# A change to a kernel

A Trainium2 kernel in raw Bass. Each change is traced through the code before it is run; then its result is given, and at the end why.

## The inputs

From the reference program:

~~~python
D_MODEL = 1024
BATCH = 1
SEQ = 1024
DEPTH = 1
DEC_BATCH = 8
DEC_SEQ = 8
PAST_LEN = 1024
PAGE_SIZE = 128
HG_HEADS = 4
HG_DK = 128
HG_DV = 128
HG_KW = HG_HEADS * HG_DK
HG_WIDTH = HG_HEADS * HG_DV
HG_CHUNK = 32
FOX_HEADS = 8
FOX_DH = 64
FOX_WIDTH = FOX_HEADS * FOX_DH
Q_BLOCK = 128
D_FF = 4 * D_MODEL
N_BRANCH = 2
N_MOD = 6
RMS_EPS = 1e-6
SPLIT_SIZES = (HG_KW, HG_KW, HG_WIDTH, HG_WIDTH, FOX_WIDTH, FOX_WIDTH, FOX_WIDTH, FOX_HEADS, N_BRANCH * D_MODEL)
IN_COLS = sum(SPLIT_SIZES)
SPLIT_IDX = [int(i) for i in np.cumsum(SPLIT_SIZES)[:-1]]
kernel_name = "hybrid_hgrn2_fox_adaln_step"
_drawn_inputs = setup_inputs
def setup_inputs(seed: int = 0) -> dict:
    key = jax.random.key(seed)
    ks = jax.random.split(key, 32)
    f32 = jnp.float32
    def nrm(k, shape, scale):
        return jax.random.normal(k, shape, f32) * scale
    n_pages = PAST_LEN // PAGE_SIZE
    n_used = DEC_BATCH * n_pages
    n_phys = n_used + max(1, n_used // 4)
    page_table = jax.random.permutation(ks[0], n_phys)[:n_used].reshape(DEC_BATCH, n_pages).astype(jnp.int32)
    return {
        'x_prompt': nrm(ks[1], (BATCH, SEQ, D_MODEL), 1.0),
        'x_sample': nrm(ks[2], (DEC_BATCH, DEC_SEQ, D_MODEL), 1.0),
        'c_prompt': nrm(ks[3], (BATCH, D_MODEL), 1.0),
        'c_sample': nrm(ks[4], (DEC_BATCH, D_MODEL), 1.0),
        'cache_k': nrm(ks[5], (DEPTH, n_phys, PAGE_SIZE, FOX_HEADS, FOX_DH), 1.0),
        'cache_v': nrm(ks[6], (DEPTH, n_phys, PAGE_SIZE, FOX_HEADS, FOX_DH), 1.0),
        'cache_logf': jax.nn.log_sigmoid(2.0 + nrm(ks[7], (DEPTH, n_phys, PAGE_SIZE, FOX_HEADS), 1.0)),
        'state_hgrn': nrm(ks[8], (DEPTH, DEC_BATCH, HG_HEADS, HG_DK, HG_DV), 0.5),
        'page_table': page_table,
        'ada_w': nrm(ks[9], (DEPTH, D_MODEL, N_MOD * D_MODEL), 0.5 * D_MODEL ** -0.5),
        'ada_b': nrm(ks[10], (DEPTH, N_MOD * D_MODEL), 0.02),
        'norm_mix_pre': 1.0 + nrm(ks[11], (DEPTH, D_MODEL), 0.02),
        'norm_mix_post': 1.0 + nrm(ks[12], (DEPTH, D_MODEL), 0.02),
        'norm_mlp_pre': 1.0 + nrm(ks[13], (DEPTH, D_MODEL), 0.02),
        'norm_mlp_post': 1.0 + nrm(ks[14], (DEPTH, D_MODEL), 0.02),
        'w_in': nrm(ks[15], (DEPTH, D_MODEL, IN_COLS), D_MODEL ** -0.5),
        'hgrn_lower_bounds': nrm(ks[16], (DEPTH + 1, HG_KW), 0.1),
        'hgrn_onorm': 1.0 + nrm(ks[17], (DEPTH, HG_DV), 0.02),
        'fox_b_f': 2.0 + nrm(ks[18], (DEPTH, FOX_HEADS), 0.1),
        'w_br_h': nrm(ks[19], (DEPTH, HG_WIDTH, D_MODEL), HG_WIDTH ** -0.5),
        'w_br_f': nrm(ks[20], (DEPTH, FOX_WIDTH, D_MODEL), FOX_WIDTH ** -0.5),
        'w_out': nrm(ks[21], (DEPTH, D_MODEL, D_MODEL), D_MODEL ** -0.5),
        'w_mlp_up': nrm(ks[22], (DEPTH, D_MODEL, D_FF), D_MODEL ** -0.5),
        'w_mlp_down': nrm(ks[23], (DEPTH, D_FF, D_MODEL), D_FF ** -0.5),
    }
def setup_inputs(seed=0):
    import zlib
    import numpy as np
    out = dict(_drawn_inputs(seed))
    spreads = {}
    factors = {'norm_mix_pre': 2.936,
     'norm_mix_post': 62.491,
     'norm_mlp_pre': 80.337,
     'norm_mlp_post': 113.319,
     'hgrn_onorm': 23.368,
     'cache_v': 2.953,
     'cache_logf': 64.0,
     'cache_k': 3.017}
    for name, (base, spread) in spreads.items():
        noise = np.random.default_rng([zlib.crc32(name.encode()), seed]).standard_normal(out[name].shape)
        drawn = base * np.exp(spread * noise) if base else spread * noise
        out[name] = __import__('jax').numpy.asarray(drawn.astype(out[name].dtype))
    for name, factor in factors.items():
        out[name] = (out[name] * factor).astype(out[name].dtype)
    return out
~~~

## The kernel

This version passes the check below. Parts that the changes do not touch are left out, as marked.

~~~python
from contextlib import ExitStack
import concourse.bass as bass
from concourse import mybir
F32 = mybir.dt.float32
F32R = mybir.dt.float32r
BF16 = mybir.dt.bfloat16
I32 = mybir.dt.int32
ALU = mybir.AluOpType
ACT = mybir.ActivationFunctionType
AX = mybir.AxisListType.X
P = 128
NEG = -1e30
EPS = 1e-6
HG_CHUNK = 32
def build_layer(nc, x_prompt, x_sample, c_prompt, c_sample, cache_k, cache_v, cache_logf, state_hgrn, page_table,
                ada_w, ada_b, norm_mix_pre, norm_mix_post, norm_mlp_pre, norm_mlp_post, w_in, hgrn_lower_bounds,
                hgrn_onorm, fox_b_f, w_br_h, w_br_f, w_out, w_mlp_up, w_mlp_down,
                y_prompt, y_sample, k_prompt, v_prompt, logf_prompt, s_prompt, k_sample, v_sample, logf_sample,
                s_sample):
    _, L, D = x_prompt.shape
    NB, LS, _ = x_sample.shape
    TS = NB * LS
    T = L + TS
    KD = D // P
    NT = L // P
    _, NPHYS, PAGE, FH, DH = cache_k.shape
    NPG = page_table.shape[1]
    PAST = NPG * PAGE
    HH, DK, DV = state_hgrn.shape[2:]
    HW, FW = HH * DK, FH * DH
    FF = w_mlp_up.shape[2]
    NM = ada_w.shape[2] // P
    NC = 1 + NB
    G = FW // P
    CP = P // HG_CHUNK
    NCH = L // HG_CHUNK
    NM1 = 2 * KD
    MB = 512
    NMB = FF // MB
    UT = MB // P
    assert (L, D, TS, PAGE, DK, DV, DH, KD, G, HH) == (1024, 1024, 64, P, P, P, 64, 8, 4, 4)
    O_HQ, O_HF, O_HI, O_HG = 0, HW, 2 * HW, 3 * HW
    O_FQ, O_FK, O_FV = 4 * HW, 4 * HW + FW, 4 * HW + 2 * FW
    O_FF = O_FV + FW
    O_MG = O_FF + FH
# ... lines 46 to 48 left out
    NV = V_L1 + HH
    U_FF, U_FOX, U_HG = 0, 1, 1 + 3 * G
    U_MG = U_HG + 4 * HH
    U_OUT = U_MG + 2 * KD
    U_MLP = U_OUT + KD
# ... lines 54 to 66 left out
    ck_v = cache_k[0].rearrange("g p h d -> g p (h d)")
    cv_v = cache_v[0].rearrange("g p h d -> g p (h d)")
    cl_v = cache_logf[0]
    x1_dram = nc.dram_tensor("x1_scratch", [P, KD, T], F32, kind="Internal").ap()
    with ExitStack() as ctx:
        def sb(name, shape, dt=F32):
            return ctx.enter_context(nc.sbuf_tensor(name, shape, dt))
        def sem(name):
            return ctx.enter_context(nc.semaphore(name))
# ... lines 76 to 78 left out
        ident = sb("ident", [P, P])
# ... lines 80 to 91 left out
        reset = sb("reset", [P, T])
# ... lines 93 to 107 left out
        v_new, k_new_tok = new_tok[0:TS, :], new_tok[TS:2 * TS, :]
        nmax, sums, rinv = sb("nmax", [P, 2]), sb("sums", [P, 16]), sb("rinv", [P, 2])
        pages = sb("pages", [1, NB * NPG], I32)
        with nc.sbuf_tensor("mix", [P, G + HH, T], F32) as mix:
            pass
        u_hi, u_lo = sb("u_hi", [P, UT, T], F32R), sb("u_lo", [P, UT, T], F32R)
        WORK = 15360
        work = sb("work", [P, WORK])
        def cut(at, *shape, rows=P):
            n = 1
            for s in shape:
                n *= s
            assert at + n <= WORK
            v = work[0:rows, at:at + n]
            if len(shape) == 2:
                v = v.rearrange("p (a b) -> p a b", b=shape[1])
            if len(shape) == 3:
                v = v.rearrange("p (a b c) -> p a b c", b=shape[1], c=shape[2])
            return v
        psum = ctx.enter_context(nc.psum_tensor("psum", [P, 8 * 512], F32))
        def bank(i, a=0, b=512, rows=P):
            return psum[0:rows, 512 * i + a:512 * i + b]
        SIDE = (T - 512) // 2
        PIECES = [(0, SIDE), (SIDE, SIDE + 512), (SIDE + 512, T)]
        def acc(slot):
            return psum[:, 1536 * slot + 512 - SIDE:1536 * slot + 512 - SIDE + T]
# ... lines 134 to 137 left out
        vecs_landed, pages_landed, past_logf_landed, x_landed, xs_landed = map(
            sem, ("vecs_landed", "pages_landed", "past_logf_landed", "x_landed", "xs_landed"))
        consts_ready, dve_consts_ready = sem("consts_ready"), sem("dve_consts_ready")
        ada_landed = [sem(f"ada_landed{i}") for i in range(3)]
        ada_used, vecs_tr, vecs_copied, c_ready, mod_ready, mod_done = map(
            sem, ("ada_used", "vecs_tr", "vecs_copied", "c_ready", "mod_ready", "mod_done"))
        x_sumsq, x_ms, x_rstd, x_scaled, h_tr, h_raw, h_split = map(
            sem, ("x_sumsq", "x_ms", "x_rstd", "x_scaled", "h_tr", "h_raw", "h_split"))
# ... lines 146 to 152 left out
        sk_landed, sv_landed, sq_ready, sk_tr, sk_copied_dve, sk_copied_act, ss_ready, smax_ready, sexp_ready = map(
            sem, ("sk_landed", "sv_landed", "sq_ready", "sk_tr", "sk_copied_dve", "sk_copied_act", "ss_ready",
                  "smax_ready", "sexp_ready"))
        sp_ready, sp_tr, spt_ready, spv_done, so_copied, s_scores_done = map(
            sem, ("sp_ready", "sp_tr", "spt_ready", "spv_done", "so_copied", "s_scores_done"))
        sig_ready, f_ready, g_ready, b_ready, eb_ready, hg_ops, hv_tr, hv_copied, hkd_tr, hkd_copied = map(
            sem, ("sig_ready", "f_ready", "g_ready", "b_ready", "eb_ready", "hg_ops", "hv_tr", "hv_copied", "hkd_tr",
                  "hkd_copied"))
# ... lines 161 to 180 left out
        order = ("pe", "act", "dve", "pool")
        passed = {e: sem(f"waits_passed_{e}") for e in order + ("sp",)}
        def past_waits(eng, me):
            eng.sem_inc(passed[me], 1)
        def phase_end(eng, me, k, wait=True):
            eng.drain().then_inc(done_of[me], 1)
            if not wait:
                return
            for o in order:
                if o != me:
                    eng.wait_ge(done_of[o], k)
        def split_hi(act, n, slot, landed):
            act.wait_ge(raw_landed[slot], landed)
            if not (isinstance(n, int) and n < 2):
                act.wait_ge(unit_done, n - 1)
            nc.scalar.activation(w_hi[:, slot, :], w_raw[:, slot, :], ACT.Copy).then_inc(w_hi_ready, 1)
        def split_lo(dve, n, slot):
            dve.wait_ge(w_hi_ready, n + 1)
            nc.vector.tensor_sub(w_lo[:, slot, :], w_raw[:, slot, :], w_hi[:, slot, :].bitcast(F32))\
                .then_inc(w_lo_ready, 1)
        def number(base, per, it, j):
            return base + j + per * it, (base + j) % 2, 16 * ((base + j) // 2 + 1) + 16 * (per // 2) * it
        def project(pe, n, slot, acc_no=None, acc_slot=None, acc_free=False, parts_ready=None):
            acc_no, acc_slot = (n, slot) if acc_no is None else (acc_no, acc_slot)
            hi, lo = h_hi, h_lo
# ... lines 206 to 221 left out
        xs_tile = cut(12288, 1024, rows=TS)
        h_tmp = [cut(13312, 512), cut(13824, 512)]
        junk = cut(14336, 1024)
        mix_tail = mix[:, :, :].rearrange("p a b -> p (a b)")[:, NT * 1024:]
        vec_rows, c_rows = cut(13312, P, rows=NV), cut(13312 + P, P, rows=NC * KD)
        xall = mix[:, :, :].rearrange("p a b -> p (a b)")[:, 0:NT * 1024].rearrange("p (t n) -> p t n", n=1024)
        past_lf = mix_tail.rearrange("p (g b h) -> p g b h", b=NB, h=FH)
# ... lines 229 to 240 left out
        sK, sKT, sV = cut(0, NPG, FW), cut(4096, G, PAST), cut(8192, NPG, FW)
        sP = cut(12288, PAST + TS, rows=TS)
        sPT = cut(13376, NPG + 1, TS)
        sQ_room = cut(13376 + 576, G * (TS + 2 * LS))
        sQ = sQ_room[:, 0:G * TS].rearrange("p (g c) -> p g c", c=TS)
        sQ_own = sQ_room.rearrange("p (g c) -> p g c", c=TS + 2 * LS)
        sPick = cut(13376 + 896, TS, rows=TS)
        sNeg = cut(13376 + 960, TS // 2, rows=TS).bitcast(BF16)
        hK, hF, hE, hN, hQ, hV, hS = (cut(T * i, T) for i in range(7))
        hg_at = 7 * T
        hB = cut(hg_at, T)
        v_by_chunk = hV[:, 0:2 * CP * P].rearrange("p (i c v) -> p i c v", c=CP, v=P)
# ... lines 253 to 278 left out
        BR_BANK = (6, 7, 6, 6, 7, 6)
        SUM_BANK = {1: 6, 2: 7, 3: 6}
        def by_batch(ap):
            return ap.rearrange("p (b l) -> p b l", l=LS)
        def per_batch(v, d):
            return v[:, d, 1:NC].unsqueeze(2).broadcast_to([P, NB, LS])
        block = ctx.enter_context(nc.Block())
        @block.sync
        def _(sp):
            def rows(at, n, src):
                sp.dma_start(vec_rows[at:at + n, :], src).then_inc(vecs_landed, 16)
# ... lines 290 to 306 left out
            def load(n, slot, src, width=P):
                if not (isinstance(n, int) and n < 2):
                    sp.wait_ge(w_lo_ready, n - 1)
                    if not isinstance(n, int):
                        past_waits(sp, "sp")
                sp.dma_start(w_raw[:, slot, :].rearrange("p (k n) -> p k n", n=width), src)\
                    .then_inc(raw_landed[slot], 16)
            load(U_FF, 0, w_in_v[:, :, O_FF:O_FF + P])
            for g in range(G):
                for j, off in enumerate((O_FK, O_FV, O_FQ)):
                    n, slot, _ = number(U_FOX, 0, 0, 3 * g + j)
                    load(n, slot, w_in_v[:, :, off + P * g:off + P * g + P])
            def load_heads(first, last):
                for i in range(first, last):
                    h, off = i // 4, (O_HF, O_HQ, O_HI, O_HG)[i % 4]
                    load(U_HG + i, (U_HG + i) % 2, w_in_v[:, :, off + P * h:off + P * h + P])
            def load_pages(page, dst, src, landed):
                for g in range(NPG):
                    sp.dma_start(dst[:, g, :], src[bass.ds(page[g], 1), :, :].rearrange("a p n -> p (a n)"))\
                        .then_inc(landed, 16)
            def page_numbers(b):
                return [sp.value_load(pages[0:1, bass.ds(b * NPG + g, 1)], min_val=0, max_val=NPHYS - 1)
                        for g in range(NPG)]
            load_heads(0, 2)
            sp.wait_ge(pages_landed, 16)
            page = page_numbers(0)
            for e in order:
                sp.wait_ge(done_of[e], 3)
            load_pages(page, sK, ck_v, sk_landed)
            load_pages(page, sV, cv_v, sv_landed)
            with sp.Fori(1, NB) as b:
                page = page_numbers(b)
                sp.wait_ge(sk_tr, 8 * b)
                past_waits(sp, "sp")
                load_pages(page, sK, ck_v, sk_landed)
                sp.wait_ge(spv_done, b)
                past_waits(sp, "sp")
                load_pages(page, sV, cv_v, sv_landed)
            load_heads(2, 4 * HH)
            with sp.Fori(0, KD // 2) as it:
                for dd in range(2):
                    for j in range(2):
# ... lines 349 to 361 left out
            for d in range(KD):
                sp.wait_ge(fin_copied, d + 1)
                sp.dma_start(yp_v[:, :, P * d:P * d + P], out_tok[d % 2][:, 0:NT, :]).then_inc(fin_stored[d % 2], 16)
                sp.dma_start(ys_v[:, P * d:P * d + P], out_tok[d % 2][0:TS, NT, :]).then_inc(fin_stored[d % 2], 16)
            for i in range(2):
                sp.wait_ge(fin_stored[i], 16 * KD)
        @block.gpsimd
        def _(pool):
# ... lines 370 to 385 left out
            pool.affine_select(out=causal_neg[:, :], in_=causal_neg[:, :], compare_op=ALU.is_ge, fill=NEG, base=0,
                               pattern=[[-1, P]], channel_multiplier=1)
            def keep(ap, base, pattern, mul, fill):
                pool.affine_select(out=ap, in_=ap, compare_op=ALU.is_ge, fill=fill, base=base, pattern=pattern,
                                   channel_multiplier=mul)
            def chunks_only(ap, n, c):
                v = ap.rearrange("p (a b) -> p a b", b=c)
                keep(ap, 0, [[1, n]], -1, 0.0)
                pool.drain()
                keep(v, 0, [[-c, n // c], [0, c]], 1, 0.0)
                pool.drain()
# ... lines 397 to 411 left out
            pool.drain().then_inc(consts_ready, 1)
            pool.dma_start(pages[:, :], page_table.rearrange("(a b) g -> a (b g)", a=1)).then_inc(pages_landed, 16)
            pool.wait_ge(x_ms, 1)
            nc.gpsimd.tensor_tensor(stat[:, :], stat[:, :], half[:, :], ALU.pow).then_inc(x_rstd, 1)
            pool.wait_ge(pages_landed, 16)
            with pool.Fori(0, NB) as b:
                for g in range(NPG):
                    page = pool.value_load(pages[0:1, bass.ds(b * NPG + g, 1)], min_val=0, max_val=NPHYS - 1)
                    pool.dma_start(past_lf[:, g, bass.ds(b, 1), :].rearrange("p a h -> p (a h)"), cl_v[bass.ds(page, 1), :, :].rearrange("a p h -> p (a h)"))\
                        .then_inc(past_logf_landed, 16)
            phase_end(pool, "pool", 1)
            phase_end(pool, "pool", 2)
            pool.memset(scan_ones, 1.0).then_inc(ones_set, 1)
            pool.wait_ge(lf_ready, 1)
            for b in range(NB):
                pool.dma_start(d_past[FH * b:FH * b + FH, PAST:PAST + LS], lf_T[:, L + LS * b:L + LS * b + LS])\
                    .then_inc(lf_new_moved, 16)
# ... lines 429 to 435 left out
                    pool.wait_ge(tok_copied, 6 * g + 6)
                    pool.dma_start(kp_v[:, :, bass.ds(g * P, P)], f_ktok).then_inc(kv_stored, 16)
                    pool.dma_start(vp_v[:, :, bass.ds(g * P, P)], f_vtok).then_inc(kv_stored, 16)
            pool.dma_start(k_sample[0].rearrange("b l h d -> (b l) (h d)"), k_new_tok[:, :]).then_inc(stored, 16)
            pool.dma_start(v_sample[0].rearrange("b l h d -> (b l) (h d)"), v_new[:, :]).then_inc(stored, 16)
            pool.wait_ge(kv_stored, 32 * G)
            pool.wait_ge(lf_out_copied, 1)
# ... lines 443 to 460 left out
            with pool.Fori(0, HH) as h:
                pool.dma_start(s_states, state_hgrn[0, :, bass.ds(h, 1), :, :].rearrange("b a k v -> k b (a v)"))\
                    .then_inc(s0_landed, 16)
                pool.wait_ge(hv_tr, h + 1)
                past_waits(pool, "pool")
                pool.memset(hV[:, 0:2 * CP * P], 0.0)
                pool.drain()
# ... lines 468 to 488 left out
            def load_br(d, slot):
                v = br_raw[slot].rearrange("p (k n) -> p k n", n=P)
                pool.dma_start(v[:, 0:HH, :], w_bh_v[:, :, bass.ds(d * P, P)]).then_inc(br_landed[slot], 16)
                pool.dma_start(v[:, HH:HH + G, :], w_bf_v[:, :, bass.ds(d * P, P)]).then_inc(br_landed[slot], 16)
# ... lines 493 to 506 left out
            def rstd(k):
                pool.wait_ge(ms_ready, k)
                nc.gpsimd.tensor_tensor(stat[:, :], stat[:, :], half[:, :], ALU.pow).then_inc(rstd_ready, 1)
# ... lines 510 to 527 left out
            def load_x1(d):
                pool.dma_start(x1b[d % 2], x1_dram[:, d, :]).then_inc(x1_back[d % 2], 16)
# ... lines 530 to 535 left out
        def _(act):
            copy, ACTIVATE = nc.scalar.copy, nc.scalar.activation
            def hi(base, per, it, j):
                n, slot, landed = number(base, per, it, j)
                split_hi(act, n, slot, landed)
# ... lines 541 to 543 left out
            act.wait_ge(vecs_tr, 1)
            ACTIVATE(vec[:, :], bank(6, 0, NV), ACT.Copy).then_inc(vecs_copied, 1)
            ACTIVATE(c_act[:, :], bank(7, 0, NC * KD), ACT.Silu).then_inc(c_ready, 1)
            act.wait_ge(x_landed, 16 * NT)
            act.wait_ge(xs_landed, 16)
# ... lines 549 to 551 left out
                act.drain()
            ACTIVATE(junk[0:TS, :], xs_tile, ACT.Square, accum_out=stat[0:TS, NT:NT + 1])
            act.drain().then_inc(x_sumsq, 1)
            act.wait_ge(mod_done, 1)
            ACTIVATE(lb[:, :], lb_diff[:, :], ACT.Sigmoid)
            ACTIVATE(omlb[:, :], lb_diff[:, :], ACT.Sigmoid, scale=-1.0)
            phase_end(act, "act", 1)
            split_hi(act, 0, 0, 16)
            split_hi(act, 1, 1, 16)
            for i in range(2 * KD):
# ... lines 562 to 566 left out
                act.drain()
                ACTIVATE(h_hi[:, d, 512 * half_no:512 * half_no + 512], h_tmp[i % 2], ACT.Copy).then_inc(h_raw, 1)
            phase_end(act, "act", 2)
            act.wait_ge(unit_done, 1)
# ... lines 571 to 612 left out
            def odd_keys(b):
                for i in range(4):
                    act.wait_ge(sk_tr, 8 * b + (2 * i + 2))
                    ACTIVATE(sKT[:, i, 512:1024], bank(5), ACT.Copy).then_inc(sk_copied_act, 1)
            def sample(b, last=False):
                act.wait_ge(smax_ready, b + 1)
                ACTIVATE(sP, psum[0:TS, 0:PAST + TS], ACT.Exp, bias=nmax[0:TS, 0:1], accum_out=sums[0:TS, 0:1])
                act.drain().then_inc(sexp_ready, 1)
                if not last:
                    odd_keys(b + 1)
# ... lines 623 to 677 left out
            def norm_rows(k):
                act.wait_ge(rb_ready, k)
                ACTIVATE(rb, psum[:, 0:T], ACT.Copy).then_inc(rb_copied, 1)
# ... lines 681 to 693 left out
            def squares(d):
                act.wait_ge(down_free, KD * (NMB - 1) + d + 3)
                if d >= 2:
                    act.wait_ge(fin_summed, d - 1)
                ACTIVATE(relu[d % 2], yT[:, d, :], ACT.Square).then_inc(fin_sq, 1)
# ... lines 699 to 735 left out
        def _(dve):
            v = nc.vector
            def lo(base, per, it, j):
                n, slot, _ = number(base, per, it, j)
                split_lo(dve, n, slot)
# ... lines 741 to 758 left out
            def times_norm(dst, row, weight, plus_one):
                w = vec[:, weight:weight + KD].unsqueeze(2).broadcast_to([P, KD, NC])
                v.scalar_tensor_tensor(dst[:, :, :], mod[:, row * KD:row * KD + KD, :], 1.0 if plus_one else 0.0, w,
                                       ALU.add, ALU.mult)
# ... lines 763 to 799 left out
            with dve.Fori(0, G // 2) as it:
                for gg in range(2):
# ... lines 802 to 813 left out
                    for a in range(18):
# ... lines 815 to 828 left out
                        if o >= 0:
# ... lines 830 to 833 left out
                            v.tensor_scalar(f_otok[:, o % NT, c:c + DH], bank(6 + o % 2, 0, DH),
                                            rinv[:, o % 2:o % 2 + 1], None, ALU.mult).then_inc(o_ready, 1)
                    dve.wait_ge(kv_stored, 32 * g + 32)
            dve.wait_ge(lf_tr, 1)
# ... lines 838 to 845 left out
            def queries(b):
                for i in range(2):
                    v.tensor_copy(sQ_own[64 * i:64 * i + 64, :, LS * i:LS * i + LS],
                                  q_new[64 * i:64 * i + 64, :, bass.ds(b * LS, LS)])
                v.tensor_copy(sPick, neg_pick_s[:, bass.ds(b, 1), :].rearrange("p a c -> p (a c)"))
                v.tensor_copy(sNeg, new_neg[:, bass.ds(b, 1), :].rearrange("p a k -> p (a k)"))
                dve.drain().then_inc(sq_ready, 1)
            def even_keys(b):
                for i in range(4):
                    dve.wait_ge(sk_tr, 8 * b + (2 * i + 1))
                    v.tensor_copy(sKT[:, i, 0:512], bank(4)).then_inc(sk_copied_dve, 1)
            def sample(b, last=False):
                dve.wait_ge(ss_ready, b + 1)
                v.tensor_reduce(nmax[0:TS, 0:1], psum[0:TS, 0:PAST + TS], axis=AX, op=ALU.max, negate=True)\
                    .then_inc(smax_ready, 1)
                if not last:
                    queries(b + 1)
                    even_keys(b + 1)
                dve.wait_ge(sexp_ready, b + 1)
                v.reciprocal(rinv[0:TS, 0:1], sums[0:TS, 0:1])
                dve.drain()
                v.tensor_scalar(sP, sP, rinv[0:TS, 0:1], None, ALU.mult).then_inc(sp_ready, 1)
                dve.wait_ge(sp_tr, b + 1)
                v.tensor_copy(sPT[:, 0:NPG, :].rearrange("p a b -> p (a b)"), bank(3))
                v.tensor_copy(sPT[0:TS, NPG, :], bank(6, 0, TS, rows=TS)).then_inc(spt_ready, 1)
                dve.wait_ge(spv_done, b + 1)
                for i in range(2):
                    copied = v.tensor_copy(
                        mix[64 * i:64 * i + 64, 0:G, bass.ds(b * LS + L, LS)],
                        bank(7, 0, 16 * G)[64 * i:64 * i + 64, :].rearrange("p (g c) -> p g c", c=16)
                        [:, :, LS * i:LS * i + LS])
                copied.then_inc(so_copied, 1)
            queries(0)
            even_keys(0)
            with dve.Fori(0, NB - 1) as b:
                sample(b)
            sample(NB - 1, last=True)
            phase_end(dve, "dve", 4)
            def chunk_ends(ap, c):
                e = ap.rearrange("p (n c) -> p n c", c=c)[:, :, c - 1:c]
                return e.broadcast_to([P, ap.shape[1] // c, c])
            dve.wait_ge(hg_zeroed, 1)
            with dve.Fori(0, HH) as h:
# ... lines 889 to 896 left out
                dve.wait_ge(g_ready, h + 1)
                v.tensor_tensor_scan(hB, reset[:, :], hF, 0.0, ALU.mult, ALU.add).then_inc(b_ready, 1)
                lo(U_HG, 4, h, 3)
                dve.wait_ge(eb_ready, h + 1)
# ... lines 901 to 967 left out
                    def ada_tile(m):
                        dve.wait_ge(ada_used, 8 * it + (NM1 // 4 + 4 * dd + m + 1))
                        at = 8 * it + (NM1 + 4 * dd + m)
                        v.tensor_tensor(mod[:, bass.ds(at, 1), :].rearrange("p a c -> p (a c)"),
                                        bank((6, 7, 7, 7)[m], 0, NC), vec[:, bass.ds(at, 1)].broadcast_to([P, NC]),
                                        ALU.add).then_inc(ada_rest_read, 1)
                    def branch(first):
                        for i in range(first, first + 3):
                            a, b = PIECES[i % 3]
                            dve.wait_ge(br_ready, 6 * d + i + 1)
                            v.tensor_mul(dst[:, a:b] if i < 3 else br_tmp[:, a:b], bank(BR_BANK[i], 0, b - a),
                                         (gate_h if i < 3 else gate_f)[:, a:b]).then_inc(br_read, 1)
# ... lines 980 to 1000 left out
            def mean_square(k):
                b = SUM_BANK[k]
                dve.wait_ge(ss_tr, k)
                v.tensor_scalar(stat[:, 0:NT], bank(b, 0, NT), 1.0 / D, EPS, ALU.mult, ALU.add)
                v.tensor_scalar(stat[0:TS, NT:NT + 1], bank(b, NT, NT + 1, rows=TS), 1.0 / D, EPS, ALU.mult, ALU.add)
                dve.drain().then_inc(ms_ready, 1)
            def scaled(dst, y, m, d):
                v.scalar_tensor_tensor(dst[:, 0:L], y[:, 0:L], m[:, d, 0:1], rb[:, 0:L], ALU.mult, ALU.mult)
                v.tensor_mul(dst[:, L:T], y[:, L:T], rb[:, L:T])
                dve.drain()
                v.tensor_tensor(by_batch(dst[:, L:T]), by_batch(dst[:, L:T]), per_batch(m, d), ALU.mult)
                dve.drain()
# ... lines 1013 to 1039 left out
            def mlp_block(it, last=False):
                for j in range(UT):
                    lo(U_MLP, 2 * UT, it, j + 1)
                    dve.wait_ge(relu_ready, UT * it + j + 1)
                    v.tensor_mul(usq, relu[j % 2], relu[j % 2])
                    dve.drain()
                    dve.wait_ge(u_hi_ready, UT * it + j + 1)
                    v.tensor_sub(u_lo[:, j, :], usq, u_hi[:, j, :].bitcast(F32))
                    dve.drain().then_inc(u_lo_ready, 1)
                for j in range(UT):
                    if not (last and j == UT - 1):
                        lo(U_MLP, 2 * UT, it, UT + j + 1)
# ... lines 1052 to 1063 left out
        def _(pe):
# ... lines 1065 to 1067 left out
            tr(bank(6, 0, NV), vec_rows[:, :], ident[0:NV, 0:NV])
            tr(bank(7, 0, NC * KD), c_rows[:, :], ident[0:NC * KD, 0:NC * KD]).then_inc(vecs_tr, 1)
            tr(bank(4, 0, LS, rows=TS), not_after[:, :, :].rearrange("p h q -> p (h q)"), ident[0:LS, 0:LS])\
                .then_inc(vecs_tr, 1)
            pe.wait_ge(c_ready, 1)
            c_cols = c_act[:, :].rearrange("p (c k) -> p k c", k=KD)
            for i in range(NM1 // 4):
                pe.wait_ge(ada_landed[i % 3], 16 * (i // 3) + 16)
                w = ada_ring[i % 3].rearrange("p (k n) -> p k n", n=512)
                for m in range(4):
                    for k in range(KD):
                        last = mm(bank(5, (4 * i + m) * NC, (4 * i + m) * NC + NC), w[:, k, P * m:P * m + P],
                                  c_cols[:, k, :], start=(k == 0), stop=(k == KD - 1))
                last.then_inc(ada_used, 1)
            pe.drain().then_inc(mod_ready, 1)
            phase_end(pe, "pe", 1)
            for d in range(KD):
                last = tr(bank(2, TS * d, TS * d + TS), xs_tile[:, P * d:P * d + P], ident[0:TS, 0:TS])
# ... lines 1086 to 1095 left out
            with pe.Fori(0, G // 2) as it:
                for gg in range(2):
# ... lines 1098 to 1101 left out
                    pe.wait_ge(acc_read, 6 * it + (U_FOX + 3 * gg + 3))
                    def four(src, dst, first):
                        for t in range(4):
                            last = tr(bank(dst, P * t, P * t + P), src[:, P * (first + t):P * (first + t) + P],
                                      ident[:, :])
                        last.then_inc(tok_tr, 1)
                    four(fvT, 2, 0)
                    four(fvT, 5, 4)
                    tr(bank(6, 0, P, rows=TS), fvT[:, L:T], ident[:, :]).then_inc(tok_tr, 1)
                    four(fkT, 7, 0)
                    pe.wait_ge(tok_copied, 6 * g + 3)
# ... lines 1113 to 1166 left out
                    pe.wait_ge(o_copied, 2 * g + 2)
            pe.wait_ge(past_logf_landed, 16 * NB * NPG)
            for g in range(NPG):
                tr(psum[0:TS, 1536 + P * g:1536 + P * g + P],
# ... lines 1171 to 1178 left out
            def keys(b):
                pe.wait_ge(sk_landed, 16 * NPG * b + 16 * NPG)
                for i in range(8):
                    if i >= 2:
                        pe.wait_ge(*((sk_copied_dve, 4 * b + i // 2), (sk_copied_act, 4 * b + i // 2))[i % 2])
                    for t in range(4):
                        last = tr(bank(4 + i % 2, P * t, P * t + P),
                                  sK[:, 4 * (i % 2) + t, P * (i // 2):P * (i // 2) + P], ident[:, :])
                    last.then_inc(sk_tr, 1)
            def sample(b, last_one=False):
                pe.wait_ge(sk_copied_dve, 4 * b + 4)
                pe.wait_ge(sk_copied_act, 4 * b + 4)
                pe.wait_ge(sq_ready, b + 1)
                new = psum[0:TS, PAST:PAST + TS]
                for c in range(2):
                    for g in range(G):
                        mm(bank(c, rows=TS), sQ[:, g, :], sKT[:, g, 512 * c:512 * c + 512], start=(g == 0), stop=False)
                    mm(bank(c, rows=TS), sPick, d_past[:, 512 * c:512 * c + 512], start=False, stop=True)
                for g in range(G):
                    mm(new, sQ[:, g, :], k_new[:, g, :], start=(g == 0), stop=False)
                mm(new, ident_b[0:TS, 0:TS], sNeg, start=False, stop=False)
                mm(new, sPick, d_past[:, PAST:PAST + LS].unsqueeze(1).broadcast_to([TS, NB, LS]), start=False,
                   stop=True).then_inc(ss_ready, 1)
                if not last_one:
                    keys(b + 1)
                pe.wait_ge(sp_ready, b + 1)
                past_waits(pe, "pe")
                for t in range(NPG):
                    tr(bank(3, TS * t, TS * t + TS), sP[:, P * t:P * t + P], ident[0:TS, 0:TS])
                tr(bank(6, 0, TS, rows=TS), sP[:, PAST:PAST + TS], ident[0:TS, 0:TS]).then_inc(sp_tr, 1)
                pe.wait_ge(spt_ready, b + 1)
                pe.wait_ge(sv_landed, 16 * NPG * b + 16 * NPG)
                for g in range(G):
                    out = bank(7, 16 * g, 16 * g + 16)
                    for t in range(NPG):
                        mm(out, sV[:, t, P * g:P * g + P], sPT[:, t, 16 * g:16 * g + 16], start=(t == 0), stop=False)
                    last = mm(out, v_new[:, P * g:P * g + P], sPT[0:TS, NPG, 16 * g:16 * g + 16], start=False,
                              stop=True)
                last.then_inc(spv_done, 1)
                pe.wait_ge(so_copied, b + 1)
            keys(0)
            with pe.Fori(0, NB - 1) as b:
                sample(b)
            sample(NB - 1, last_one=True)
            phase_end(pe, "pe", 4)
            pe.wait_ge(hg_zeroed, 1)
            with pe.Fori(0, HH) as h:
                for j in range(4):
# ... lines 1227 to 1229 left out
                for t in range(NT):
                    tr(psum[:, P * t:P * t + P], hV[:, P * t:P * t + P], ident[:, :])
                tr(bank(2, 0, P, rows=TS), hV[:, L:T], ident[:, :]).then_inc(hv_tr, 1)
                pe.wait_ge(hg_ops, 2 * h + 2)
                for t in range(NT):
                    tr(psum[:, 1536 + P * t:1536 + P * t + P], hK[:, P * t:P * t + P], ident[:, :])
                tr(bank(5, 0, P, rows=TS), hK[:, L:T], ident[:, :]).then_inc(hkd_tr, 1)
                pe.wait_ge(hv_copied, h + 1)
                pe.wait_ge(hkd_copied, h + 1)
                for t in range(NT + 1):
                    if t < NT:
                        cols = slice(P * t, P * t + P)
                        if t >= 2:
                            pe.wait_ge(a_masked, (NT + 1) * h + t - 1)
                        mm(bank(2 + t % 2, 0, P), hN[:, cols], hQ[:, cols], start=True, stop=True).then_inc(a_ready, 1)
                        if t >= 2:
                            pe.wait_ge(s_ready, NCH * h + CP * (t - 1))
                        pe.wait_ge(v_spread, NT * h + t + 1)
                        mm(bank(t % 2), h_kdtok[:, t, :], v_by_chunk[:, t % 2, :, :].rearrange("p c v -> p (c v)"),
                           start=True, stop=True).then_inc(ds_ready, 1)
                    e = t - 1
                    if e >= 0:
# ... lines 1252 to 1288 left out
                    def ada_tile(m, gate_after):
                        pe.wait_ge(ada_rest_landed, 64 * d + (16 * m + 16))
                        pe.wait_ge(*gate_after)
                        w = ada_raw.rearrange("p (k n) -> p k n", n=P)
                        for k in range(KD):
                            last = mm(bank((6, 7, 7, 7)[m], 0, NC), w[:, k, :], c_cols[:, k, :], start=(k == 0),
                                      stop=(k == KD - 1))
                        last.then_inc(ada_used, 1)
# ... lines 1297 to 1326 left out
            def clear_sums(k):
                mm(bank(SUM_BANK[k], 0, NT + 1), ident[:, :], zero[:, :], start=True, stop=False,
                   skip_group_check=True)
            def add_sums(k, squares, ready, count, done=None):
                pe.wait_ge(ready, count)
                for t in range(NT + 1):
                    r = P if t < NT else TS
                    last = mm(bank(SUM_BANK[k], t, t + 1, rows=r), squares[:, P * t:P * t + r], ones[:, 0:1],
                              start=False, stop=True, skip_group_check=True)
                if done is not None:
                    last.then_inc(done, 1)
                return last
            def norm_rows(k, last_sum):
                last_sum.then_inc(ss_tr, 1)
                pe.wait_ge(rstd_ready, k)
                for t in range(NT + 1):
                    r = P if t < NT else TS
                    last = mm(psum[:, P * t:P * t + r], stat[0:r, t:t + 1].broadcast_to([r, P]), ident[0:r, 0:r],
                              start=True, stop=True)
                last.then_inc(rb_ready, 1)
# ... lines 1347 to 1422 left out
_INS = ['x_prompt', 'x_sample', 'c_prompt', 'c_sample', 'cache_k', 'cache_v', 'cache_logf', 'state_hgrn', 'page_table',
        'ada_w', 'ada_b', 'norm_mix_pre', 'norm_mix_post', 'norm_mlp_pre', 'norm_mlp_post', 'w_in',
        'hgrn_lower_bounds', 'hgrn_onorm', 'fox_b_f', 'w_br_h', 'w_br_f', 'w_out', 'w_mlp_up', 'w_mlp_down']
def kernel(**inputs):
# ... lines 1427 to 1436 left out
    for name in _INS:
        a = _np.ascontiguousarray(inputs[name])
        arrays[f"in_{name}"] = a
        args.append(nc.dram_tensor(f"in_{name}", a.shape, _mybir.dt.from_np(a.dtype), kind="ExternalInput").ap())
    for i, shape in enumerate(outs):
        args.append(nc.dram_tensor(f"out_{i}", tuple(shape), F32, kind="ExternalOutput").ap())
# ... lines 1443 to 1446 left out
~~~

## The check

Each version is built for the chip and then run in the instruction-level simulator with its race detector on. The run must end, and the outputs must be finite and agree with the reference within bounds. A version can fail by a data race, a semaphore race, a deadlock, NaN or inf, wrong values, a read of memory that it has not written, or a refusal by the build. The simulator fills memory that was never written with NaN and refuses most reads of bytes that still belong to an earlier tile.

## Change 1, to the kernel above

~~~diff
--- before.py
+++ after.py
@@ -139,6 +139,7 @@
             sem, ("vecs_landed", "pages_landed", "past_logf_landed", "x_landed", "xs_landed"))
         consts_ready, dve_consts_ready = sem("consts_ready"), sem("dve_consts_ready")
         ada_landed = [sem(f"ada_landed{i}") for i in range(3)]
+        mod_rows_copied = sem("mod_rows_copied")
         ada_used, vecs_tr, vecs_copied, c_ready, mod_ready, mod_done = map(
             sem, ("ada_used", "vecs_tr", "vecs_copied", "c_ready", "mod_ready", "mod_done"))
         x_sumsq, x_ms, x_rstd, x_scaled, h_tr, h_raw, h_split = map(
@@ -153,8 +154,8 @@
         sk_landed, sv_landed, sq_ready, sk_tr, sk_copied_dve, sk_copied_act, ss_ready, smax_ready, sexp_ready = map(
             sem, ("sk_landed", "sv_landed", "sq_ready", "sk_tr", "sk_copied_dve", "sk_copied_act", "ss_ready",
                   "smax_ready", "sexp_ready"))
-        sp_ready, sp_tr, spt_ready, spv_done, so_copied, s_scores_done = map(
-            sem, ("sp_ready", "sp_tr", "spt_ready", "spv_done", "so_copied", "s_scores_done"))
+        sp_tr, spt_ready, spv_done, so_copied, so_tr = map(
+            sem, ("sp_tr", "spt_ready", "spv_done", "so_copied", "so_tr"))
         sig_ready, f_ready, g_ready, b_ready, eb_ready, hg_ops, hv_tr, hv_copied, hkd_tr, hkd_copied = map(
             sem, ("sig_ready", "f_ready", "g_ready", "b_ready", "eb_ready", "hg_ops", "hv_tr", "hv_copied", "hkd_tr",
                   "hkd_copied"))
@@ -222,6 +223,7 @@
         xs_tile = cut(12288, 1024, rows=TS)
         h_tmp = [cut(13312, 512), cut(13824, 512)]
         junk = cut(14336, 1024)
+        mod_rows = [reset[0:NC, 512 * i:512 * i + 512] for i in range(2)]
         mix_tail = mix[:, :, :].rearrange("p a b -> p (a b)")[:, NT * 1024:]
         vec_rows, c_rows = cut(13312, P, rows=NV), cut(13312 + P, P, rows=NC * KD)
         xall = mix[:, :, :].rearrange("p a b -> p (a b)")[:, 0:NT * 1024].rearrange("p (t n) -> p t n", n=1024)
@@ -246,6 +248,7 @@
         sQ_own = sQ_room.rearrange("p (g c) -> p g c", c=TS + 2 * LS)
         sPick = cut(13376 + 896, TS, rows=TS)
         sNeg = cut(13376 + 960, TS // 2, rows=TS).bitcast(BF16)
+        sO = cut(13376 + 992, FW, rows=TS)
         hK, hF, hE, hN, hQ, hV, hS = (cut(T * i, T) for i in range(7))
         hg_at = 7 * T
         hB = cut(hg_at, T)
@@ -334,14 +337,21 @@
                 sp.wait_ge(done_of[e], 3)
             load_pages(page, sK, ck_v, sk_landed)
             load_pages(page, sV, cv_v, sv_landed)
-            with sp.Fori(1, NB) as b:
-                page = page_numbers(b)
-                sp.wait_ge(sk_tr, 8 * b)
+            page = page_numbers(1)
+            sp.wait_ge(sk_tr, 8)
+            load_pages(page, sK, ck_v, sk_landed)
+            with sp.Fori(1, NB - 1) as b:
+                page = page_numbers(b + 1)
+                sp.wait_ge(sk_tr, 8 * b + 8)
                 past_waits(sp, "sp")
                 load_pages(page, sK, ck_v, sk_landed)
+                page = page_numbers(b)
                 sp.wait_ge(spv_done, b)
                 past_waits(sp, "sp")
                 load_pages(page, sV, cv_v, sv_landed)
+            page = page_numbers(NB - 1)
+            sp.wait_ge(spv_done, NB - 1)
+            load_pages(page, sV, cv_v, sv_landed)
             load_heads(2, 4 * HH)
             with sp.Fori(0, KD // 2) as it:
                 for dd in range(2):
@@ -413,15 +423,10 @@
             pool.dma_start(pages[:, :], page_table.rearrange("(a b) g -> a (b g)", a=1)).then_inc(pages_landed, 16)
             pool.wait_ge(x_ms, 1)
             nc.gpsimd.tensor_tensor(stat[:, :], stat[:, :], half[:, :], ALU.pow).then_inc(x_rstd, 1)
-            pool.wait_ge(pages_landed, 16)
-            with pool.Fori(0, NB) as b:
-                for g in range(NPG):
-                    page = pool.value_load(pages[0:1, bass.ds(b * NPG + g, 1)], min_val=0, max_val=NPHYS - 1)
-                    pool.dma_start(past_lf[:, g, bass.ds(b, 1), :].rearrange("p a h -> p (a h)"), cl_v[bass.ds(page, 1), :, :].rearrange("a p h -> p (a h)"))\
-                        .then_inc(past_logf_landed, 16)
             phase_end(pool, "pool", 1)
             phase_end(pool, "pool", 2)
             pool.memset(scan_ones, 1.0).then_inc(ones_set, 1)
+            pool.wait_ge(pages_landed, 16)
             pool.wait_ge(lf_ready, 1)
             for b in range(NB):
                 pool.dma_start(d_past[FH * b:FH * b + FH, PAST:PAST + LS], lf_T[:, L + LS * b:L + LS * b + LS])\
@@ -436,6 +441,13 @@
                     pool.wait_ge(tok_copied, 6 * g + 6)
                     pool.dma_start(kp_v[:, :, bass.ds(g * P, P)], f_ktok).then_inc(kv_stored, 16)
                     pool.dma_start(vp_v[:, :, bass.ds(g * P, P)], f_vtok).then_inc(kv_stored, 16)
+                    for i in range(NB // G):
+                        b = (NB // G) * g + i
+                        for j in range(NPG):
+                            page = pool.value_load(pages[0:1, bass.ds(b * NPG + j, 1)], min_val=0, max_val=NPHYS - 1)
+                            pool.dma_start(past_lf[:, j, bass.ds(b, 1), :].rearrange("p a h -> p (a h)"),
+                                           cl_v[bass.ds(page, 1), :, :].rearrange("a p h -> p (a h)"))\
+                                .then_inc(past_logf_landed, 16)
             pool.dma_start(k_sample[0].rearrange("b l h d -> (b l) (h d)"), k_new_tok[:, :]).then_inc(stored, 16)
             pool.dma_start(v_sample[0].rearrange("b l h d -> (b l) (h d)"), v_new[:, :]).then_inc(stored, 16)
             pool.wait_ge(kv_stored, 32 * G)
@@ -552,6 +564,9 @@
                 act.drain()
             ACTIVATE(junk[0:TS, :], xs_tile, ACT.Square, accum_out=stat[0:TS, NT:NT + 1])
             act.drain().then_inc(x_sumsq, 1)
+            for i in range(NM1 // 4):
+                act.wait_ge(ada_used, i + 1)
+                ACTIVATE(mod_rows[i % 2], bank(i, rows=NC), ACT.Copy).then_inc(mod_rows_copied, 1)
             act.wait_ge(mod_done, 1)
             ACTIVATE(lb[:, :], lb_diff[:, :], ACT.Sigmoid)
             ACTIVATE(omlb[:, :], lb_diff[:, :], ACT.Sigmoid, scale=-1.0)
@@ -854,32 +869,42 @@
                 for i in range(4):
                     dve.wait_ge(sk_tr, 8 * b + (2 * i + 1))
                     v.tensor_copy(sKT[:, i, 0:512], bank(4)).then_inc(sk_copied_dve, 1)
-            def sample(b, last=False):
+            def largest(b):
                 dve.wait_ge(ss_ready, b + 1)
                 v.tensor_reduce(nmax[0:TS, 0:1], psum[0:TS, 0:PAST + TS], axis=AX, op=ALU.max, negate=True)\
                     .then_inc(smax_ready, 1)
+            def mixed(b):
+                dve.wait_ge(so_tr, b + 1)
+                for i in range(2):
+                    v.tensor_copy(
+                        mix[64 * i:64 * i + 64, 0:G, bass.ds(b * LS + L, LS)],
+                        diagonal(bank(6, TS, TS + G * TS)[64 * i:64 * i + 64, :], LS * i))
+            def diagonal(ap, at):
+                s = ap[:, at:at + 1]
+                return bass.AP(tensor=s.tensor, offset=s.offset, ap=[s.ap[0], [TS + 2 * LS, G], [1, LS]])
+            def sample(b, first=False, last=False):
                 if not last:
                     queries(b + 1)
                     even_keys(b + 1)
-                dve.wait_ge(sexp_ready, b + 1)
-                v.reciprocal(rinv[0:TS, 0:1], sums[0:TS, 0:1])
-                dve.drain()
-                v.tensor_scalar(sP, sP, rinv[0:TS, 0:1], None, ALU.mult).then_inc(sp_ready, 1)
                 dve.wait_ge(sp_tr, b + 1)
                 v.tensor_copy(sPT[:, 0:NPG, :].rearrange("p a b -> p (a b)"), bank(3))
                 v.tensor_copy(sPT[0:TS, NPG, :], bank(6, 0, TS, rows=TS)).then_inc(spt_ready, 1)
+                if not first:
+                    mixed(b - 1)
+                v.reciprocal(rinv[0:TS, 0:1], sums[0:TS, 0:1])
+                if not last:
+                    largest(b + 1)
+                dve.drain()
                 dve.wait_ge(spv_done, b + 1)
-                for i in range(2):
-                    copied = v.tensor_copy(
-                        mix[64 * i:64 * i + 64, 0:G, bass.ds(b * LS + L, LS)],
-                        bank(7, 0, 16 * G)[64 * i:64 * i + 64, :].rearrange("p (g c) -> p g c", c=16)
-                        [:, :, LS * i:LS * i + LS])
-                copied.then_inc(so_copied, 1)
+                v.tensor_scalar(sO, bank(7, rows=TS), rinv[0:TS, 0:1], None, ALU.mult).then_inc(so_copied, 1)
             queries(0)
             even_keys(0)
-            with dve.Fori(0, NB - 1) as b:
+            largest(0)
+            sample(0, first=True)
+            with dve.Fori(1, NB - 1) as b:
                 sample(b)
             sample(NB - 1, last=True)
+            mixed(NB - 1)
             phase_end(dve, "dve", 4)
             def chunk_ends(ap, c):
                 e = ap.rearrange("p (n c) -> p n c", c=c)[:, :, c - 1:c]
@@ -1071,14 +1096,20 @@
                 .then_inc(vecs_tr, 1)
             pe.wait_ge(c_ready, 1)
             c_cols = c_act[:, :].rearrange("p (c k) -> p k c", k=KD)
+            def mod_columns(i):
+                pe.wait_ge(mod_rows_copied, i + 1)
+                for m in range(4):
+                    tr(bank(5, (4 * i + m) * NC, (4 * i + m) * NC + NC), mod_rows[i % 2][:, P * m:P * m + P],
+                       ident[0:NC, 0:NC])
             for i in range(NM1 // 4):
                 pe.wait_ge(ada_landed[i % 3], 16 * (i // 3) + 16)
                 w = ada_ring[i % 3].rearrange("p (k n) -> p k n", n=512)
-                for m in range(4):
-                    for k in range(KD):
-                        last = mm(bank(5, (4 * i + m) * NC, (4 * i + m) * NC + NC), w[:, k, P * m:P * m + P],
-                                  c_cols[:, k, :], start=(k == 0), stop=(k == KD - 1))
+                for k in range(KD):
+                    last = mm(bank(i, rows=NC), c_cols[:, k, :], w[:, k, :], start=(k == 0), stop=(k == KD - 1))
                 last.then_inc(ada_used, 1)
+                if i >= 1:
+                    mod_columns(i - 1)
+            mod_columns(NM1 // 4 - 1)
             pe.drain().then_inc(mod_ready, 1)
             phase_end(pe, "pe", 1)
             for d in range(KD):
@@ -1185,7 +1216,7 @@
                         last = tr(bank(4 + i % 2, P * t, P * t + P),
                                   sK[:, 4 * (i % 2) + t, P * (i // 2):P * (i // 2) + P], ident[:, :])
                     last.then_inc(sk_tr, 1)
-            def sample(b, last_one=False):
+            def scores(b):
                 pe.wait_ge(sk_copied_dve, 4 * b + 4)
                 pe.wait_ge(sk_copied_act, 4 * b + 4)
                 pe.wait_ge(sq_ready, b + 1)
@@ -1199,27 +1230,37 @@
                 mm(new, ident_b[0:TS, 0:TS], sNeg, start=False, stop=False)
                 mm(new, sPick, d_past[:, PAST:PAST + LS].unsqueeze(1).broadcast_to([TS, NB, LS]), start=False,
                    stop=True).then_inc(ss_ready, 1)
+            def output_columns(b):
+                pe.wait_ge(so_copied, b + 1)
+                past_waits(pe, "pe")
+                for g in range(G):
+                    last = tr(bank(6, TS + TS * g, TS + TS * g + TS), sO[:, P * g:P * g + P], ident[0:TS, 0:TS])
+                last.then_inc(so_tr, 1)
+            def sample(b, first=False, last_one=False):
                 if not last_one:
                     keys(b + 1)
-                pe.wait_ge(sp_ready, b + 1)
+                pe.wait_ge(sexp_ready, b + 1)
                 past_waits(pe, "pe")
                 for t in range(NPG):
                     tr(bank(3, TS * t, TS * t + TS), sP[:, P * t:P * t + P], ident[0:TS, 0:TS])
-                tr(bank(6, 0, TS, rows=TS), sP[:, PAST:PAST + TS], ident[0:TS, 0:TS]).then_inc(sp_tr, 1)
+                tr(bank(6, 0, TS, rows=TS), sP[:, PAST:PAST + TS], ident[0:TS, 0:TS])
+                if not first:
+                    output_columns(b - 1)
+                pe.drain().then_inc(sp_tr, 1)
+                if not last_one:
+                    scores(b + 1)
                 pe.wait_ge(spt_ready, b + 1)
                 pe.wait_ge(sv_landed, 16 * NPG * b + 16 * NPG)
-                for g in range(G):
-                    out = bank(7, 16 * g, 16 * g + 16)
-                    for t in range(NPG):
-                        mm(out, sV[:, t, P * g:P * g + P], sPT[:, t, 16 * g:16 * g + 16], start=(t == 0), stop=False)
-                    last = mm(out, v_new[:, P * g:P * g + P], sPT[0:TS, NPG, 16 * g:16 * g + 16], start=False,
-                              stop=True)
-                last.then_inc(spv_done, 1)
-                pe.wait_ge(so_copied, b + 1)
+                for t in range(NPG):
+                    mm(bank(7, rows=TS), sPT[:, t, :], sV[:, t, :], start=(t == 0), stop=False)
+                mm(bank(7, rows=TS), sPT[0:TS, NPG, :], v_new[:, :], start=False, stop=True).then_inc(spv_done, 1)
             keys(0)
-            with pe.Fori(0, NB - 1) as b:
+            scores(0)
+            sample(0, first=True)
+            with pe.Fori(1, NB - 1) as b:
                 sample(b)
             sample(NB - 1, last_one=True)
+            output_columns(NB - 1)
             phase_end(pe, "pe", 4)
             pe.wait_ge(hg_zeroed, 1)
             with pe.Fori(0, HH) as h:
~~~

### Trace

1. The hunks, in order.
- Semaphores: `mod_rows_copied` and `so_tr` added; `sp_ready` and `s_scores_done` dropped.
- `mod_rows`: two views of `reset[0:9]`, columns 0:512 and 512:1024.
- `sO`: `work` rows 0:64 at 14368, 512 wide.
- SP: K pages load one batch earlier than V pages.
- Pool: the `past_lf` loads move from phase 1 into the group loop, with the `pages_landed` wait.
- ACT: four copies, banks 0 to 3 into `mod_rows`.
- DVE: `sample` splits into `largest`, `mixed`, `diagonal`; normalisation moves to bank 7 into `sO`.
- PE phase 1: ada matmuls swap operands into banks 0 to 3, then transposes into bank 5.
- PE sample: `scores`, `output_columns` (bank 6, columns 64:320), one PV group over bank 7, `sp_tr` on a drain.

2. `mod_rows` and `reset`. `reset` is declared on its own: `reset = sb("reset", [P, T])`. Its printed reader is `v.tensor_tensor_scan(hB, reset[:, :], hF, 0.0, ALU.mult, ALU.add)` in the head loop after phase 4, over all 128 partitions and all 1088 columns. The new copy writes partitions 0:9, columns 0:512 for i = 0, 2 and 512:1024 for i = 1, 3. After phase 1 those bytes hold ada products of tiles 2 and 3. Is `reset` filled before or after that? The lines that fill it are left out. The diff adds no write that restores it. Two cases follow.
- Filled with the early constants (`consts_ready`, `dve_consts_ready`): the multiplier of the scan is overwritten for k-rows 0 to 8 over the whole prompt. The products are c times ada_w at scale about 0.3, so the scan state becomes state × small number + log f. That stays finite and small, the exponentials stay finite, and `s_prompt` and `y_prompt` come out wrong. The copies are ordered behind `ada_used`, which follows `c_ready` and `vecs_tr`, and the transposes behind `vecs_tr` need `ident`; whether that chain covers the fill of `reset` is in omitted waits.
- Filled after phase 1: the borrow is closed by `phase_end(act, "act", 1)` and `phase_end(pe, "pe", 1)`.
The name sits among the persistent constants beside `ident`, with `chunks_only` and `keep` built before `consts_ready`. This stays open.

3. Ada ring. NM1 // 4 = 4. ACT copy i waits `ada_used` ≥ i+1 and reads bank i. Copy 2 rewrites `mod_rows[0]`; was it read? PE order is mm0, mm1, `mod_columns(0)`, mm2 (increments to 3). The Trainium skill, TensorE: Matmul & The Clock Gate, states that matmuls start and end in program order and that a transpose is a matmul, so `ada_used` = 3 follows those reads. Copy 3 waits for 4, after `mod_columns(1)`. Each `mod_columns(i)` waits `mod_rows_copied` ≥ i+1. Banks 0 to 3 are distinct from bank 5. Output is 9 partitions × 512, one bank. Bank 5 columns (4i+m)·9 match the old layout, last 135:144. `ada_used` still ends at 4, as `NM1 // 4 + 4 * dd + m + 1` needs. ACT reaches the copies after `x_sumsq`, which needs no PE result beyond `vecs_tr`: no cycle with `mod_done`.

4. `sO` space. 14368 + 512 = 14880 ≤ 15360. `sNeg` occupies 14336:14368, so the two touch without overlap. First write is DVE `sample(0)`, first read `output_columns(0)` behind `so_copied` ≥ 1.

5. SP loads. K1 waits `sk_tr` ≥ 8 (keys(0) done). Trip b = 1: K2 waits 16, V1 waits `spv_done` ≥ 1. Trip b = 6: K7 waits 56, V6 waits 6. Tail: V7 waits 7. Eight K sets and eight V sets, each behind the reader of the previous one, so `16 * NPG * b + 128` is met only by complete sets. Cycle? K2 needs keys(1) in PE `sample(0)`, which needs K1. V1 needs PV(0). K3 needs keys(2) in `sample(1)`, before PV(1), and V1 was issued before K3's wait. No loop closes.

6. Moved `past_lf` loads. `past_lf` is `mix_tail`, flat 8192:8704 of `mix` (8 × 1088 = 8704), which lies in `mix[:, 7, 576:1088]`. The FoX group outputs go to `mix[:, 0:G]`, flat below 4352. b = 2g + i covers 0 to 7; 64 DMAs give 1024 = `16 * NB * NPG`, and PE waits for that total. `pages_landed` is waited before the loop. g is a loop value here, used already in `bass.ds(g * P, P)`.

7. Banks 0 to 2. `scores(b+1)` writes them after `pe.wait_ge(sexp_ready, b + 1)`, which follows exp(b), itself after `largest(b)`. `largest(b+1)` rewrites `nmax` after `ss_ready` ≥ b+2, so after exp(b) read it. Exp(b+1) rewrites `sP` after `smax_ready` ≥ b+2; the transposes of `sP` were drained before `scores(b+1)`. `sums` is rewritten by exp(b+1); `v.reciprocal` precedes `largest(b + 1)` on the in-order DVE queue, and its increment fires on completion. The reciprocal's read follows `sp_tr` ≥ b+1, hence `sexp_ready` ≥ b+1.

8. Banks 3 and 6. PE `sample(b+1)` writes both; DVE `sample(b)` reads bank 3, bank 6 0:64, then `mixed(b-1)` reads 64:320. `spt_ready` is incremented before `mixed`, so it does not cover it. The other chain: `mixed(b-1)` → `largest(b+1)` → `smax_ready` ≥ b+2 → exp(b+1) → `sexp_ready` ≥ b+2 → PE writes. That holds for b = 0 to 6. Last trip: DVE `sample(7)` runs `mixed(6)`, drains, then increments `so_copied` to 8; `output_columns(7)` waits for 8; `mixed(7)` waits `so_tr` ≥ 8. DVE reads of bank 6 begin only after the drained `sp_tr`.

9. Bank 7 and `sO`. PV(b+1) overwrites bank 7 after `output_columns(b)` waited `so_copied` ≥ b+1. `sO` is rewritten in DVE `sample(b+1)` after `mixed(b)` waited `so_tr` ≥ b+1. `rinv` is drained before its use; the next reciprocal comes after the `sp_tr` wait, which follows `so_copied`. `sPT` is rewritten after `sp_tr` ≥ b+2, drained after PV(b).

10. Queries and keys. `queries(b+1)` rewrites `sQ` after `largest(b)` saw `ss_ready` ≥ b+1 and a drain (b = 0: the wait in `largest(0)`). ACT `odd_keys(b+1)` follows `smax_ready` ≥ b+1. PE keys(b+1) needs DVE at the start of `sample(b)`, which needs only PV(b-1), and ACT after exp(b). Both are available.

11. Values. Row (2g+i)·8 + l of `sO` is head 2g+i; column 128g + 64i + d is its output. Transpose g puts it at partition 64i + d, column 64 + 64g + 16g + 8i + l. `diagonal` gives offset 64 + 8i, step 80, count 4, then 8: g = 3, i = 1 ends at 320. Correct. Dim 0 is the original partition dim. Exp values lie in [0, 1], sums ≥ 1.

12. Weighing. The sample pipeline, SP schedule and ada ring close on printed lines. The riskiest new access is the ACT write into `reset[0:9]`, which a later printed line reads whole as the scan multiplier, with no restoring write in the diff. No printed line closes it. If `reset` is an early constant, wrong finite values follow on every schedule, with a race report possible ahead of that; if it is filled later, the version passes. The forecast leans slightly to wrong values.

Verdict before the run: it gives wrong values (chance of passing: 44 in 100).

### Result

The version passed the check.

## Why change 1 passed

A near version failed with a data race:

~~~text
RaceCondition: Single-core race (core 0)
WRITE(rinv) without proper synchronization with prior op READ(rinv) which is DVE instruction #455, but this WRITE is only synchronized with DVE instructions through #454.
Prior Instruction I-4111 : DVE TensorScalarPtr wait:S[spv_done]>=R[DVE_tmp_4037] out=[dt.float32@work_set+14368:[[15360, 64], [1, 512]]] in=[dt.float32@psum_set+3584:[[4096, 64], [1, 512]], dt.float32@rinv_set:[[2, 64], [1, 1]]] op0=AluOpType.mult reverse0=False op1=AluOpType.bypass reverse1=False apply_transpose=False is_tensor_scalar_addr=False is_scalar_tensor_tensor=False is_tensor_tensor_scan=False negate_second_output=False  update:S[so_copied]++1
[cut]
~~~

From that version to this one:

~~~diff
--- before.py
+++ after.py
@@ -342,12 +342,12 @@
             load_pages(page, sK, ck_v, sk_landed)
             with sp.Fori(1, NB - 1) as b:
+                page = page_numbers(b + 1)
+                sp.wait_ge(sk_tr, 8 * b + 8)
+                past_waits(sp, "sp")
+                load_pages(page, sK, ck_v, sk_landed)
                 page = page_numbers(b)
                 sp.wait_ge(spv_done, b)
                 past_waits(sp, "sp")
                 load_pages(page, sV, cv_v, sv_landed)
-                page = page_numbers(b + 1)
-                sp.wait_ge(sk_tr, 8 * b + 8)
-                past_waits(sp, "sp")
-                load_pages(page, sK, ck_v, sk_landed)
             page = page_numbers(NB - 1)
             sp.wait_ge(spv_done, NB - 1)
@@ -887,6 +887,4 @@
                     queries(b + 1)
                     even_keys(b + 1)
-                dve.wait_ge(sexp_ready, b + 1)
-                v.reciprocal(rinv[0:TS, 0:1], sums[0:TS, 0:1])
                 dve.wait_ge(sp_tr, b + 1)
                 v.tensor_copy(sPT[:, 0:NPG, :].rearrange("p a b -> p (a b)"), bank(3))
@@ -894,4 +892,5 @@
                 if not first:
                     mixed(b - 1)
+                v.reciprocal(rinv[0:TS, 0:1], sums[0:TS, 0:1])
                 if not last:
                     largest(b + 1)
~~~

The tightest place is the reuse of `rinv` across trips. The message's prior instruction I-4111 is `v.tensor_scalar(sO, bank(7, rows=TS), rinv[0:TS, 0:1], ...)`: output at 14368, PSUM at 3584 = 7 × 512, update of `so_copied`. The rule comes from the message: a write must be synchronised with an earlier read, even when both are DVE instructions.

In the near version `v.reciprocal` stood behind `sexp_ready` alone. That chain starts at `largest(b + 1)`, issued before the read, which fits "only synchronized … through #454" against #455. Trips with `queries` have its `dve.drain()` in between; `sample(NB - 1, last=True)` skips it. The write is cut from the message, so the pair is likely the last reciprocal against the read of trip 6.

In this version the reciprocal follows `dve.wait_ge(sp_tr, b + 1)`. For b = 7, PE raises `sp_tr` to 8 by a drain after `output_columns(6)`, which waits for `so_copied` ≥ 7, raised by that very read. The `so_tr` wait in `mixed(b - 1)` gives the same order. Before the change, the read itself raised `sp_ready`, and the `sp_tr` wait after it ordered the next trip's reciprocal behind it.

The Trainium skill, VectorE: DVE Perf Modes, measures stale same-engine read-after-write; it reports nothing on write-after-read. Neither version was run on the chip.

The trace in hindsight. Steps 2 and 12 went wrong. Step 2 admitted that the fill of `reset` is left out, then argued "The name sits among the persistent constants beside `ident`", and step 12 turned that into "leans slightly to wrong values". `sb("reset", [P, T])` shows allocation, not the time of the fill. No printed line fills `reset`, so no printed line supported a fault. The printed code also shows setup done late: `pool.memset(scan_ones, 1.0)` after phase 2, and `dve.wait_ge(hg_zeroed, 1)` just before the head loop. With every printed check closed, the forecast should have been a pass. The passing version keeps the write into `reset[0:9]`, and its outputs agreed; a later fill is likely, not shown.

Step 9 closed the real risk: "the next reciprocal comes after the `sp_tr` wait, which follows `so_copied`". Step 12 did not name it as the riskiest access. One slip in step 8: `mixed(b-1)` runs for b from 1, not 0.

To carry over. When a pipelined loop peels its last trip, check that each rewrite of a small same-engine buffer such as `rinv` still has a drain or a semaphore chain from the previous trip's read. When a change borrows a buffer whose fill is not printed, the place of its declaration is no evidence of when it is filled.
